# A change to a kernel

A Trainium2 kernel in Tile. Each change is traced through the code before it is run; then its result is given, and at the end why.

## The inputs

From the reference program:

~~~python
D_MODEL = 1024
BATCH = 1
SEQ = 256
DEPTH = 1
HEAD_DIM = 64
N_HEADS_A = 8
DILATED_PATTERNS = ((128, 1), (512, 4), (2048, 16))
N_HEADS_B = 4
DIFF_V_DIM = 2 * HEAD_DIM
WIDTH_A = N_HEADS_A * HEAD_DIM
WIDTH_B = N_HEADS_B * DIFF_V_DIM
N_ALIBI_HEADS = N_HEADS_A + N_HEADS_B
ALIBI_IDX_A = (0, 1, 3, 4, 6, 7, 9, 10)
ALIBI_IDX_B = (2, 5, 8, 11)
IN_SIZES = (WIDTH_A, WIDTH_A, WIDTH_A,
            N_HEADS_B * 2 * HEAD_DIM, N_HEADS_B * 2 * HEAD_DIM, WIDTH_B,
            D_MODEL, D_MODEL)
IN_TOTAL = sum(IN_SIZES)
Q_BLOCK = 128
MASK_VALUE = -1e30
N_EXPERTS = 32
TOP_K = 4
D_EXPERT = D_MODEL
SWIGLU_ALPHA = 1.702
SWIGLU_LIMIT = 7.0
MOE_BLOCK = 256
LN_EPS = 1e-5
SUBLN_EPS = 1e-5
DEEPNORM_ALPHA = (2.0 * DEPTH) ** 0.25
DEEPNORM_BETA = (8.0 * DEPTH) ** -0.25
kernel_name = "hybrid_dilated_diffattn_moe_encoder"
_drawn_inputs = setup_inputs
def setup_inputs(seed: int = 0) -> dict:
    key = jax.random.key(seed)
    ks = jax.random.split(key, 24)
    f32 = jnp.float32
    def nrm(k, shape, scale):
        return jax.random.normal(k, shape, f32) * scale
    col_scale = np.ones((IN_TOTAL,), np.float32)
    offs = np.concatenate([[0], np.cumsum(IN_SIZES)])
    col_scale[offs[2]:offs[3]] = DEEPNORM_BETA
    col_scale[offs[5]:offs[6]] = DEEPNORM_BETA
    return {
        "x": jax.random.normal(ks[0], (BATCH, SEQ, D_MODEL), f32),
        "w_in": nrm(ks[1], (DEPTH, D_MODEL, IN_TOTAL), D_MODEL ** -0.5) * jnp.asarray(col_scale),
        "b_in": nrm(ks[2], (DEPTH, IN_TOTAL), 0.01),
        "lambda_q1": nrm(ks[3], (DEPTH, HEAD_DIM), 0.1),
        "lambda_k1": nrm(ks[4], (DEPTH, HEAD_DIM), 0.1),
        "lambda_q2": nrm(ks[5], (DEPTH, HEAD_DIM), 0.1),
        "lambda_k2": nrm(ks[6], (DEPTH, HEAD_DIM), 0.1),
        "subln_g": 1.0 + nrm(ks[7], (DEPTH, DIFF_V_DIM), 0.02),
        "w_proj_a": nrm(ks[8], (DEPTH, WIDTH_A, D_MODEL), WIDTH_A ** -0.5),
        "w_proj_b": nrm(ks[9], (DEPTH, WIDTH_B, D_MODEL), WIDTH_B ** -0.5),
        "w_out": nrm(ks[10], (DEPTH, D_MODEL, D_MODEL), D_MODEL ** -0.5 * DEEPNORM_BETA),
        "b_out": nrm(ks[11], (DEPTH, D_MODEL), 0.01),
        "ln1_g": 1.0 + nrm(ks[12], (DEPTH, D_MODEL), 0.02),
        "ln1_b": nrm(ks[13], (DEPTH, D_MODEL), 0.02),
        "w_router": nrm(ks[14], (DEPTH, D_MODEL, N_EXPERTS), D_MODEL ** -0.5),
        "b_router": nrm(ks[15], (DEPTH, N_EXPERTS), 0.01),
        "w_up": nrm(ks[16], (DEPTH, N_EXPERTS, D_MODEL, 2 * D_EXPERT), D_MODEL ** -0.5),
        "b_up": nrm(ks[17], (DEPTH, N_EXPERTS, 2 * D_EXPERT), 0.01),
        "w_down": nrm(ks[18], (DEPTH, N_EXPERTS, D_EXPERT, D_MODEL), D_EXPERT ** -0.5 * DEEPNORM_BETA),
        "b_down": nrm(ks[19], (DEPTH, N_EXPERTS, D_MODEL), 0.01),
        "ln2_g": 1.0 + nrm(ks[20], (DEPTH, D_MODEL), 0.02),
        "ln2_b": nrm(ks[21], (DEPTH, D_MODEL), 0.02),
    }
def setup_inputs(seed=0):
    import zlib
    import numpy as np
    out = dict(_drawn_inputs(seed))
    spreads = {}
    factors = {'lambda_q1': 4.454,
     'lambda_k1': 3.542,
     'lambda_q2': 41.794,
     'subln_g': 6.367,
     'b_out': 4.079,
     'b_router': 4.124,
     'b_up': 8.0,
     'b_down': 8.0,
     'ln2_g': 8.695,
     'ln2_b': 8.113}
    for name, (base, spread) in spreads.items():
        noise = np.random.default_rng([zlib.crc32(name.encode()), seed]).standard_normal(out[name].shape)
        drawn = base * np.exp(spread * noise) if base else spread * noise
        out[name] = __import__('jax').numpy.asarray(drawn.astype(out[name].dtype))
    for name, factor in factors.items():
        out[name] = (out[name] * factor).astype(out[name].dtype)
    return out
~~~

## The kernel

This version passes the check below. Parts that the changes do not touch are left out, as marked.

~~~python
import math
from contextlib import ExitStack
import numpy as np
import concourse.bass as bass
import concourse.tile as tile
from concourse import mybir
from concourse._compat import with_exitstack
F32 = mybir.dt.float32
F32R = mybir.dt.float32r
BF16 = mybir.dt.bfloat16
I32 = mybir.dt.int32
AF = mybir.ActivationFunctionType
ALU = mybir.AluOpType
PSUM = bass.MemoryType.PSUM
DRAM = bass.MemoryType.DRAM
P = 128
D = 1024
T = 256
NT = T // P
KD = D // P
NE = 32
TOPK = 4
CAP = 64
HD = 64
FE = 1024
ALPHA = 2.0 ** 0.25
LAM0 = 0.8 - 0.6 * math.exp(0.0)
EPS = 1e-5
LIMIT = 7.0
SWA = 1.702
BIG = 3.0e38
SLOPES = (2.0 ** (-8.0 * np.arange(1, 13) / 12.0)).astype(np.float32)
IDX_A = (0, 1, 3, 4, 6, 7, 9, 10)
IDX_B = (2, 5, 8, 11)
C_ID, C_TRI, C_IO, C_DIST, C_NLC = 0, 128, 256, 384, 896
C_SEL = 1408
C_ALL = 1440
def constants():
    c = np.zeros((P, C_ALL), np.float32)
    p = np.arange(P)
    c[:, C_ID:C_ID + P] = np.eye(P)
    c[:, C_TRI:C_TRI + P] = (p[:, None] < p[None, :])
    c[:, C_IO:C_IO + P] = (p % CAP + 1)[None, :]
    c[:, C_SEL:] = (p[:, None] % NE == np.arange(NE)[None, :])
    t = np.arange(T)
    d = np.abs(t[:, None] - t[None, :])
    n = (d <= 64).astype(int) + (d % 4 == 0) + (d % 16 == 0)
    nlc = np.where(n > 0, -np.log(np.maximum(n, 1)), 1e30)
    for tt in range(NT):
        c[:, C_DIST + tt * T:C_DIST + (tt + 1) * T] = d[tt * P:(tt + 1) * P]
        c[:, C_NLC + tt * T:C_NLC + (tt + 1) * T] = nlc[tt * P:(tt + 1) * P]
    return c
def bcast(ap, n, inner):
    return bass.AP(tensor=ap.tensor, offset=ap.offset, ap=[[0, n], [1, inner]])
@with_exitstack
def encoder(ctx, tc, x, xt, w_mix, b_in, lam, b_out, ln1b, cols, b_r, w_ex, b_up, b_dn,
            cst, out):
    nc = tc.nc
    V, S, G, PE = nc.vector, nc.scalar, nc.gpsimd, nc.tensor
    big = ctx.enter_context(tc.tile_pool(name="big", bufs=1))
    const = ctx.enter_context(tc.tile_pool(name="const", bufs=1))
    small = ctx.enter_context(tc.tile_pool(name="small", bufs=2))
    moe = ctx.enter_context(tc.tile_pool(name="moe", bufs=1))
    SLOTS = ("a0", "a1", "a2", "qa", "qb", "tab", "v", "pt", "p", "gbc", "oa", "ob", "ga", "bup", "gb", "s1", "s2", "s0", "w0", "w1",
             "x0", "x1")
    def slot(n, dt=F32):
        return big.tile([P, 2048], dt, name=f"r_{n}", tag=f"r_{n}")
    def part(t, lo, n, a):
        return t[:, lo:lo + n].rearrange("p (a b) -> p a b", a=a)
    ident = const.tile([P, P], F32, name="ident")
    io1 = const.tile([P, P], F32, name="io1")
    ones = const.tile([P, P], F32, name="ones")
    V.memset(ones, 1.0)
    epsc = const.tile([P, 1], F32, name="epsc")
    V.memset(epsc, EPS)
    sel = const.tile([P, NE], BF16, name="sel")
    bupp = const.tile([P, 2 * FE], BF16, name="bupp")
    x1 = const.tile([P, NT, D], F32, name="x1")
    posm = const.tile([P, NT, NE], F32, name="posm")
    gat = const.tile([P, NT, NE], F32, name="gat")
    gatT = const.tile([NE + 1, NT, P], F32, name="gatT")
    cnti = const.tile([P, NE + 1], I32, name="cnti")
    here = {}
    stream = [("g", 0), ("u", 0)]
    for e in range(NE):
        stream += [(("g", e + 1), ("d", e), ("u", e + 1)), (("d", e),)][e == NE - 1]
    stream = [(b, e, m) for b, e in stream for m in range(4)]
    LAST = [SLOTS[(stream.index(("u", NE - 2, 0)) + i) % len(SLOTS)] for i in range(2)]
    def load():
        n = len(here)
        b, e, m = stream[n]
        r = slot(SLOTS[n % len(SLOTS)])
        here[b, e, m] = part(r, 0, 2048, 2)
        c = 1024 if n == len(stream) - 1 else 2048
        for i in range(0, 2048, c):
            nc.sync.dma_start(r[:, i:i + c], w_ex[e, 4 * "gud".index(b) + m, :, i:i + c])
    def weights(b, e):
        while (b, e, 3) not in here:
            load()
        return lambda k: here[b, e, k // 2][:, k % 2]
    with ExitStack() as c1:
        c1.enter_context(tc.manual_schedule())
        psm = c1.enter_context(tc.tile_pool(name="psm", bufs=4, space=PSUM))
        pss = c1.enter_context(tc.tile_pool(name="pss", bufs=1, space=PSUM))
        pst = c1.enter_context(tc.tile_pool(name="pst", bufs=2, space=PSUM))
        xraw = x1.rearrange("p a (c t) -> p (a c) t", t=T)
        xtv = xt.rearrange("(k p) t -> p k t", p=P)
        sl = [slot(n) for n in ("s0", "s1", "s2")]
        slabs = {}
        def load_slab(n, c=2048):
            slabs[n] = sl[n % 3]
            for i in range(0, 2048, c):
                nc.sync.dma_start(slabs[n][:, i:i + c], w_mix[n, :, i:i + c])
        slabs[0] = sl[0]
        for k in range(0, 4, 2):
            nc.sync.dma_start(xraw[:, k:k + 2], xtv[:, k:k + 2])
            nc.sync.dma_start(slabs[0][:, k * 512:(k + 2) * 512], w_mix[0, :, k * 512:(k + 2) * 512])
        nc.sync.dma_start(xraw[:, 4:], xtv[:, 4:])
        bcol = const.tile([P, 73], F32, name="bcol")
        S.dma_start(bcol, cols[:, 0:73])
        load_slab(1)
        v = part(slot("v"), 0, 2048, NT)
        tb = slot("tab")
        dist, nlc, vbc = (part(tb, a, b, NT) for a, b in ((0, 512), (512, 512), (1024, 1024)))
        nc.sync.dma_start(vbc[:, 0], bcast(b_in[1024:1536], P, 512))
        load_slab(2)
        xs2 = [part(slot(n, F32R), 0, 2048, 4) for n in ("x0", "x1")]
        xhl = [xs2[k // 4][:, k % 4] for k in range(KD)]
        nbq = const.tile([P, 41], F32, name="nbq")
        V.tensor_scalar(nbq, bcol[:, :41], -0.125, None, op0=ALU.mult)
        g08 = const.tile([P, 1], F32, name="g08")
        V.tensor_scalar(g08, bcol[:, 40:41], 1.0 - LAM0, None, op0=ALU.mult)
        ws = [slot("w0", F32R), slot("w1", F32R)]
        pieces_in = {}
        def split(n):
            m, i = n // 4, n % 4
            src = slabs[m][:, i * 512:(i + 1) * 512]
            w = ws[n // 2 % 2][:, n % 2 * 1024:n % 2 * 1024 + 1024]
            h, l = w[:, :512], w[:, 512:]
            if m in (2, 3, 8, 9):
                S.activation(h, src, AF.Copy, scale=-0.125)
                V.scalar_tensor_tensor(l, src, -0.125, h.bitcast(F32), op0=ALU.mult, op1=ALU.subtract)
            else:
                S.copy(h, src)
                (G if i == 3 and m or i == 1 and 0 < m < 18 else V).tensor_sub(l, src, h.bitcast(F32))
            pieces_in[n] = w
            if i == 3 and m + 3 < 28:
                load_slab(m + 3)
        hooks = {}
        def at(n, f, *a):
            hooks.setdefault(n, []).append((f, a))
        def next_piece(n):
            if n + 3 < 28 * 4:
                split(n + 3)
            for f, a in hooks.pop(n - 1, ()):
                f(*a)
            return pieces_in.pop(n)
        def products_f(os, n):
            for i in range(4):
                w = next_piece(n + i)
                for j in range(2):
                    for a in range(2):
                        x2 = xhl[2 * i + a]
                        h, l = (w[:, b + a * 256 + j * P:b + a * 256 + (j + 1) * P] for b in (0, 512))
                        if i == 3 and a == 1:
                            PE.matmul(os[j][:, :T], l, x2[:, :T], start=False, stop=False)
                            PE.matmul(os[j], h, x2, start=False, stop=True)
                        else:
                            PE.matmul(os[j], h, x2, start=i == 0 and a == 0, stop=False)
                            PE.matmul(os[j][:, :T], l, x2[:, :T], start=False, stop=False)
        def products_t(os, n, data, ks, last):
            for i, k in enumerate(ks):
                w = next_piece(n + i)
                for tt in range(NT):
                    h, l = data(k, tt)
                    PE.matmul(os[tt], h, w[:, :512], start=k == 0, stop=False)
                    PE.matmul(os[tt], h, w[:, 512:], start=False, stop=False)
                    PE.matmul(os[tt], l, w[:, :512], start=False, stop=k == last)
        def products_q(o, w, i, tt):
            for a in range(2):
                k = 2 * i + a
                (h, l), wh, wl = merged(k, tt), w[:, a * 256:(a + 1) * 256], w[:, 512 + a * 256:512 + (a + 1) * 256]
                PE.matmul(o, h, wh, start=k == 0, stop=False)
                PE.matmul(o, h, wl, start=False, stop=False)
                PE.matmul(o, l, wh, start=False, stop=k == KD - 1)
        def banks():
            return [psm.tile([P, 512], F32, name="pt", tag="mm") for _ in range(2)]
        qk = [part(slot(n), 0, 2048, 8) for n in ("qa", "qb")]
        gates = [part(slot(n), 0, 2048, NT) for n in ("ga", "gb")]
        gbc = slot("gbc")
        def x_of(k, tt):
            return xhl[k][:, tt * P:(tt + 1) * P], xhl[k][:, T + tt * P:T + (tt + 1) * P]
        def unit(n):
            b, c, u = n // 6, n // 2 % 3, n % 2
            pt = banks()
            if n >= 12 or c == 0:
                products_t(pt, 4 * n, x_of, range(KD), KD - 1)
            else:
                products_f(pt, 4 * n)
            for i in range(2):
# ... lines 201 to 206 left out
                elif c == 0:
                    V.tensor_add(v[:, i, b * 512:b * 512 + 512], pt[i], vbc[:, b])
                else:
                    f = 12 * b + 4 * (c - 1) + 2 * u + i
                    o = qk[b][:, 4 * (c - 1) + 2 * u + i]
                    S.activation(o, pt[i][:, :T], AF.Identity, bias=(bcol if c == 2 else nbq)[:, f:f + 1], scale=1.0)
                    V.tensor_add(o, pt[i][:, T:], o)
        rp, rt = slot("p"), slot("pt")
        ps_ = [part(rp, i * 512, 512, NT) for i in range(4)]
        pTs = [part(rt, i * 512, 512, NT) for i in range(2)]
        tabs_ = [part(rt, 1024 + i * 512, 512, NT) for i in range(2)]
        count = {}
        def turn(name, ts):
            count[name] = count.get(name, -1) + 1
            return ts[count[name] % len(ts)]
        oT = [part(slot(n, F32R), 0, 2048, 8) for n in ("oa", "ob")]
        ob = moe.tile([P, 4, T], F32, name="ob", tag="xe1")
        def table(head, masked):
            t = turn("tab", tabs_)
            if masked:
                S.activation(t, dist, AF.Copy, scale=float(SLOPES[head]))
                G.tensor_add(t, t, nlc)
            else:
                S.activation(t, dist, AF.Copy, scale=float(SLOPES[head]))
            return t
        def softmaxes(b, c, tabs):
            sc = pss.tile([P, 2, NT, T], F32, name="sc")
            for tt in range(NT):
                for j in range(2):
                    js = slice(j * HD, (j + 1) * HD)
                    PE.matmul(sc[:, j, tt], qk[b][js, c, tt * P:(tt + 1) * P], qk[b][js, 4 + c], start=True, stop=True)
            nm = small.tile([P, 4], F32, name="nm")
            z = small.tile([P, 4], F32, name="z")
            ps = []
            for j in range(2):
                p = turn("p", ps_)
                for tt in range(NT):
                    i = 2 * j + tt
                    s = moe.tile([P, T], F32, name="s", tag=("gc", "sg", "at", "y2")[i])
# ... lines 246 to 249 left out
            rz = small.tile([P, 4], F32, name="rz")
# ... lines 251 to 253 left out
        def transposed(p, e):
            tp = pst.tile([P, NT, T], F32, name="pt", tag="tp")
            for st in range(NT):
                for tt in range(NT):
                    PE.transpose(tp[:, st, tt * P:(tt + 1) * P], p[:, tt, st * P:(st + 1) * P], ident)
            t = turn("pT", pTs)
            (S.copy if e is S else V.tensor_copy)(t, tp)
            return t
        def scaled_a(hp):
            ps, rz = held[0, hp]
            for j in range(2):
                V.tensor_scalar(ps[j][:, 0], ps[j][:, 0], rz[:, 2 * j:2 * j + 1], None, op0=ALU.mult)
                S.activation(ps[j][:, 1], ps[j][:, 1], AF.Copy, scale=rz[:, 2 * j + 1:2 * j + 2])
        def turned_a(hp):
            held[0, hp] = [transposed(p, e) for p, e in zip(held[0, hp][0], (S, V))]
        def values_a(hp):
            pts = held.pop((0, hp))
            pv = psm.tile([P, 512], F32, name="pv", tag="mm")[:, :T]
            for st in range(NT):
                for j in range(2):
                    c = (2 * hp + j) * HD
                    PE.matmul(pv[j * HD:(j + 1) * HD], v[:, st, c:c + HD], pts[j][:, st], start=st == 0,
                              stop=st == NT - 1)
            S.copy(oT[0][:, hp], pv)
            V.tensor_sub(oT[0][:, 4 + hp], pv, oT[0][:, hp].bitcast(F32))
        def scaled_b(h):
            (p1, p2), rz = held[1, h]
            nl2 = small.tile([P, 2], F32, name="nl2")
            V.tensor_scalar(nl2, rz[:, 2:4], nlam, None, op0=ALU.mult)
            for tt in range(NT):
                S.activation(p2[:, tt], p2[:, tt], AF.Copy, scale=nl2[:, tt:tt + 1])
                V.scalar_tensor_tensor(p1[:, tt], p1[:, tt], rz[:, tt:tt + 1], p2[:, tt], op0=ALU.mult, op1=ALU.add)
        def turned_b(h):
            held[1, h] = transposed(held[1, h][0][0], S)
        def values_b(h):
            dT = held.pop((1, h))
            pv = psm.tile([P, 512], F32, name="pv", tag="mm")[:, :T]
            c = 512 + h * P
            for st in range(NT):
                PE.matmul(pv, v[:, st, c:c + P], dT[:, st], start=st == 0, stop=st == NT - 1)
            S.copy(ob[:, h], pv)
        def squares_b():
            sq = part(rp, 0, 1024, 4)
            ms = pst.tile([P, 512], F32, name="pt", tag="tp")
            for h in range(4):
                S.activation(sq[:, h], ob[:, h], AF.Square)
                for tt in range(NT):
                    i = 2 * h + tt
                    PE.matmul(ms[:, i:i + 1], sq[:, h, tt * P:(tt + 1) * P], ones[:, 0:1], start=True, stop=True)
            S.activation(rq, ms[:, 0:8], AF.Sqrt, bias=epsc, scale=1.0 / P)
            V.reciprocal(rq, rq)
        def subln_b():
            rb = pss.tile([P, 8, P], F32, name="sc")
            for i in range(8):
                PE.matmul(rb[:, i], rq[:, i:i + 1].to_broadcast([P, P]), ident, start=True, stop=True)
            for h in range(4):
                V.scalar_tensor_tensor(ob[:, h], ob[:, h], g08, rb[:, 2 * h:2 * h + 2].rearrange("p a b -> p (a b)"),
                                       op0=ALU.mult, op1=ALU.mult)
        def parts_b():
            S.copy(oT[1][:, 0:4], ob)
            V.tensor_sub(oT[1][:, 4:8], ob, oT[1][:, 0:4].bitcast(F32))
        rq = small.tile([P, 8], F32, name="rq")
        lamt = moe.tile([P, 4, HD], F32, name="lamt", tag="oh", bufs=2)
        wr = moe.tile([P, KD, NE], F32, name="wr", tag="ot", bufs=2)
        trif = moe.tile([P, P], F32, name="trif", tag="ot", bufs=2)
        brr = small.tile([1, NE], F32, name="brr")
        def small_loads():
            nc.sync.dma_start(tb[:, 0:1024], cst[:, C_DIST:C_DIST + 1024])
            nc.sync.dma_start(ident, cst[:, C_ID:C_ID + P])
            nc.sync.dma_start(vbc[:, 1], bcast(b_in[2560:3072], P, 512))
            nc.sync.dma_start(lamt.rearrange("p a b -> p (a b)"), bcast(lam, P, 4 * HD))
        def more_loads():
            nc.sync.dma_start(wr.rearrange("p a b -> p (a b)"), cols[:, 73:73 + KD * NE])
            nc.sync.dma_start(brr, b_r[None, :])
            nc.sync.dma_start(trif, cst[:, C_TRI:C_TRI + P])
            nc.sync.dma_start(io1, cst[:, C_IO:C_IO + P])
            nc.sync.dma_start(sums, cst[:, C_SEL:])
        def x_loads():
            for tt in range(NT):
                nc.sync.dma_start(xs[:, tt], x[tt * P:(tt + 1) * P])
            nc.sync.dma_start(bo, bcast(b_out, P, D))
        def gate_rows():
            nc.sync.dma_start(gbc, bcast(b_in[3072:5120], P, 2048))
        def lambdas():
            lp = moe.tile([P, 2, HD], F32, name="lp", tag="og")
            V.tensor_mul(lp, lamt[:, 0:2], lamt[:, 2:4])
            ls = small.tile([P, 2], F32, name="ls")
            V.tensor_reduce(ls, lp, axis=mybir.AxisListType.X, op=ALU.add)
            le = small.tile([P, 2], F32, name="le")
            S.activation(le, ls, AF.Exp)
            V.tensor_sub(nlam, le[:, 1:2], le[:, 0:1])
            V.tensor_scalar(nlam, nlam, -LAM0, None, op0=ALU.add)
# ... lines 346 to 360 left out
        def bias_op():
            if bias_ops:
                bias_ops.pop(0)()
        xs = x1
        bo = moe.tile([P, D], F32, name="bo", tag="xe0")
        def residual_in(tt):
            V.scalar_tensor_tensor(xs[:, tt], xs[:, tt], ALPHA, bo, op0=ALU.mult, op1=ALU.add)
        def sigmoids(br, c):
            g = gates[br][:, :, c:c + 512]
            S.activation(g, g, AF.Sigmoid)
        wrg = moe.tile([P, KD, NE], F32, name="wrg", tag="oh", bufs=2)
        sums = const.tile([P, NE], F32, name="sums")
        lgb = const.tile([1, NE], F32, name="lgb")
        csm = const.tile([P, NE], F32, name="csm")
        lgbb = const.tile([P, NE], F32, name="lgbb")
        ones16 = const.tile([P, P], BF16, name="ones16")
        tri16 = const.tile([P, P], BF16, name="tri16")
        def router_parts(i):
# ... lines 379 to 382 left out
            elif i == 1:
                pl = pst.tile([P, 512], F32, name="pt", tag="tp")
# ... lines 385 to 392 left out
            else:
                pl = pst.tile([P, 512], F32, name="pt", tag="tp")
                PE.matmul(pl[:, 64:64 + NE], ones[0:1], lgb, start=True, stop=True)
                V.tensor_copy(lgbb, pl[:, 64:64 + NE])
        nlam = const.tile([P, 1], F32, name="nlam")
        def x_parts(k):
            q, xr = slice(k % 4, k % 4 + 2), xraw[:, k:k + 2]
            S.copy(xs2[k // 4][:, q, :T], xr)
            V.tensor_sub(xs2[k // 4][:, q, T:], xr, xs2[k // 4][:, q, :T].bitcast(F32))
        dummy = small.tile([P, 1], F32, name="dummy")
        tables = {}
        def tables_a(hp):
            tables[0, hp] = [table(IDX_A[2 * hp + j], True) for j in range(2)]
        def table_b(h):
            tables[1, h] = [table(IDX_B[h], False)] * 2
        def scores(b, c):
            softmaxes(b, c, tables.pop((b, c)))
# ... lines 410 to 447 left out
        def merged(k, tt):
            return mh[:, k, tt * P:(tt + 1) * P], ml[:, k, tt * P:(tt + 1) * P]
        def merge(h, br):
            pt = banks()
            products_t(pt, 80 + 8 * h + 4 * br, lambda k, tt: (oT[br][:, k, tt * P:(tt + 1) * P],
                                                              oT[br][:, 4 + k, tt * P:(tt + 1) * P]), range(4), 3)
            for tt in range(NT):
                c = slice(h * 512, (h + 1) * 512)
                g = gates[br][:, tt, c]
                V.tensor_mul(g, pt[tt], g)
                if br:
                    V.tensor_add(g, g, gates[0][:, tt, c])
        def merged_turned(h, tts):
            for tt in tts:
                tp = pst.tile([P, 4, P], F32, name="pt", tag="tp")
                for k in range(4):
                    PE.transpose(tp[:, k], gates[1][:, tt, (4 * h + k) * P:(4 * h + k + 1) * P], ident)
                o = slice(4 * h, 4 * h + 4), slice(tt * P, (tt + 1) * P)
                S.copy(mh[:, o[0], o[1]], tp)
                V.tensor_sub(ml[:, o[0], o[1]], tp, mh[:, o[0], o[1]].bitcast(F32))
# ... lines 468 to 474 left out
        st = const.tile([P, NT, 4, 6], F32, name="st")
        lgq = pss.tile([P, NT, 512], F32, name="lgq", tag="sc")
        lgp = lgq[:, :, P:P + NE]
        lq = moe.tile([P, NT, P], F32, name="lq", tag="og")
        def turned_x(u, tt, xT):
            tp = pst.tile([P, 2, P], F32, name="pt", tag="tp")
            for j in range(2):
                PE.transpose(tp[:, j], xs[:, tt, (2 * u + j) * P:(2 * u + j + 1) * P], ident)
            S.copy(xT[:, tt], tp)
        def logits(u, tt, xT):
            for j in range(2):
                k = 2 * u + j
                g = slice(k % 4 * NE, (k % 4 + 1) * NE)
                if u < 3:
                    PE.matmul(lgq[g, tt, :P], wrg[:, k], xT[:, tt, j], start=k < 4, stop=k >= 2)
                else:
                    PE.matmul(lgp[:, tt], xT[:, tt, j], wrg[:, k], start=False, stop=j == 1)
        def summed(u, tt, py):
            xq = xs[:, tt, u * 256:(u + 1) * 256]
            V.tensor_add(xq, py[tt], xq)
            V.bn_stats(st[:, tt, u], xq)
        mv = small.tile([P, NT, 2], F32, name="mv")
        rs = small.tile([P, NT], F32, name="rs")
        ri = small.tile([P, NT], F32, name="ri")
        nmr = small.tile([P, NT], F32, name="nmr")
        lg = const.tile([P, NT, NE], F32, name="lg")
        top = const.tile([P, NT, 8], F32, name="top")
        nv1 = small.tile([P, NT], F32, name="nv1")
        rep = const.tile([P, NT, NE], F32, name="rep")
        ex = const.tile([P, NT, NE], F32, name="ex")
        s16 = const.tile([P, NT, NE], BF16, name="s16")
        zs = small.tile([P, NT], F32, name="zs")
        V.memset(top, BIG)
        def stats(tt):
            V.bn_aggr(mv[:, tt], st[:, tt].rearrange("p a b -> p (a b)"))
            S.activation(rs[:, tt:tt + 1], mv[:, tt, 1:2], AF.Sqrt, bias=epsc, scale=1.0)
            V.reciprocal(ri[:, tt:tt + 1], rs[:, tt:tt + 1])
        def normed(tt):
            t = slice(tt, tt + 1)
            V.scalar_tensor_tensor(nmr[:, t], mv[:, tt, 0:1], -1.0, ri[:, t], op0=ALU.mult, op1=ALU.mult)
            for q in range(2):
                c = slice(q * 512, (q + 1) * 512)
                S.activation(x1[:, tt, c], xs[:, tt, c], AF.Identity, bias=nmr[:, t], scale=ri[:, t])
        def largest(tt):
            V.scalar_tensor_tensor(lg[:, tt], lgp[:, tt], ri[:, tt:tt + 1], lgbb, op0=ALU.mult, op1=ALU.add)
            t8 = small.tile([P, 8], F32, name="t8")
            V.max(t8, lg[:, tt])
            V.tensor_copy(top[:, tt, :TOPK], t8[:, :TOPK])
            V.match_replace(rep[:, tt], top[:, tt], lg[:, tt], -BIG)
            V.tensor_scalar(s16[:, tt], rep[:, tt], -1e38, None, op0=ALU.is_lt)
        xTs = [moe.tile([P, NT, 2, P], F32, name="xT", tag=t) for t in ("gc", "sg", "at", "y2")]
        def both(f, u):
            for tt in range(NT):
                f(u, tt, xTs[u])
        def logit_sums():
            for tt in range(NT):
                PE.matmul(lgp[:, tt], lq[:, tt], sums, start=True, stop=False)
# ... lines 532 to 535 left out
        py = banks()
# ... lines 537 to 540 left out
        py = banks()
# ... lines 542 to 545 left out
        for tt in range(NT):
            summed(2, tt, [p[:, :256] for p in py])
        py = [p[:, :256] for p in banks()]
        pieces = [next_piece(108 + i) for i in range(4)]
        def quarter(tt, i):
            products_q(py[tt], pieces[i], i, tt)
# ... lines 552 to 556 left out
        for tt in range(NT):
# ... lines 558 to 570 left out
        spare = psm.tile([P, 512], F32, name="pt", tag="mm")
        def spare_products(n):
            for _ in range(n):
                PE.matmul(spare[:, :P], ident, ident, start=True, stop=True)
# ... lines 575 to 583 left out
        rk = pst.tile([P, 512], F32, name="pt", tag="tp")
        for tt in range(NT):
# ... lines 586 to 593 left out
    def onehot(pos):
        oh = moe.tile([P, NT, 2, CAP], F32, name="oh", tag="oh", bufs=2)
        sh = [P, NT, 2, CAP]
        V.tensor_tensor(oh, io1[:, :].rearrange("p (a b) -> p a b", a=2)[:, None].to_broadcast(sh),
                        pos[:, :, :, None].to_broadcast(sh), op=ALU.is_equal)
        return oh
    def gather_half(ps, oh, xe, h, tag="m", also=None):
        px = ps.tile([P, 4, P], F32, name="px", tag=tag)
# ... lines 602 to 612 left out
    def gates_of(ps, oh, i, g):
        sh = [P, NT, 2, CAP]
        og = moe.tile([P, NT, 2, CAP], F32, name="og", tag="og")
        V.tensor_mul(og, oh[:, :, i:i + 1].to_broadcast(sh), g[:, :, None, None].to_broadcast(sh))
        po = ps.tile([P, NT, P], F32, name="po", tag="m")
        for tt in range(NT):
            PE.transpose(po[:, tt], og[:, tt].rearrange("p a b -> p (a b)"), ident)
        ot = moe.tile([P, NT, P], F32, name="ot", tag="ot", bufs=2)
        V.tensor_copy(ot, po)
        return ot
    def up(ps, tag, xe, i, w, bias, o, hooks=()):
        pu = ps.tile([P, 512], F32, name="p" + tag)
        hooks = dict(hooks)
        for h in range(2):
            bias(pu[h * CAP:(h + 1) * CAP], o + h * 512)
        for k in range(KD):
            for h in range(2):
                PE.matmul(pu[h * CAP:(h + 1) * CAP], xe[:, k, i * CAP:(i + 1) * CAP],
                          w(k)[:, h * 512:(h + 1) * 512], start=False, stop=k == KD - 1)
            if k in hooks:
                hooks[k]()
        return pu
    def gate(pg):
        gc = moe.tile([P, 512], F32, name="gc", tag="gc")
        V.tensor_scalar(gc, pg, LIMIT, None, op0=ALU.min)
        sg = moe.tile([P, 512], F32, name="sg", tag="sg")
        S.activation(sg, gc, AF.Sigmoid, scale=SWA)
        V.tensor_mul(sg, sg, gc)
        return sg
    def glu(pu, sg):
        uc = moe.tile([P, 512], F32, name="uc", tag="gc")
        V.tensor_scalar(uc, pu, LIMIT, -LIMIT, op0=ALU.min, op1=ALU.max)
        V.scalar_tensor_tensor(uc, uc, 1.0, sg, op0=ALU.add, op1=ALU.mult)
        return uc
    def turned(ps, a):
        pa = ps.tile([P, 4, P], F32, name="pa", tag="m")
        for j in range(4):
            PE.transpose(pa[:, j], a[:, j * P:(j + 1) * P], ident)
        at = moe.tile([P, 4, P], F32, name="at", tag="at")
        S.copy(at, pa)
        return at
    def down(ps, at, w):
        pd = ps.tile([P, 512], F32, name="pd")
        for k in range(KD):
            for dh in range(2):
                PE.matmul(pd[dh * CAP:(dh + 1) * CAP], at[:, k % 4, k // 4 * CAP:(k // 4 + 1) * CAP],
                          w(k)[:, dh * 512:(dh + 1) * 512], start=k == 0, stop=k == KD - 1)
        y = moe.tile([P, 512], F32, name="y2", tag="y2")
        S.copy(y, pd)
        return y
    def routed(o, tt, dh, ot, y, start, stop):
        q = slice(dh * CAP, (dh + 1) * CAP)
        PE.matmul(o, ot[q, tt], y[q], start=start, stop=stop)
    with ExitStack() as c2:
        acc_ps = c2.enter_context(tc.tile_pool(name="acc_ps", bufs=1, space=PSUM, reuse_waits="tile"))
        ps = c2.enter_context(tc.tile_pool(name="ps", bufs=1, space=PSUM, reuse_waits="tile"))
        acc = [[acc_ps.tile([P, 512], F32, name=f"acc{tt}{dh}") for dh in range(2)] for tt in range(NT)]
        ordered = ExitStack()
        ordered.enter_context(tc.manual_schedule())
        def softmax4():
            V.tensor_scalar(nv1, top[:, :, 0], -1.0, None, op0=ALU.mult)
            for tt in range(NT):
                S.activation(ex[:, tt], lg[:, tt], AF.Exp, bias=nv1[:, tt:tt + 1], scale=1.0)
            V.tensor_mul(ex, ex, s16)
            V.tensor_reduce(zs, ex, axis=mybir.AxisListType.X, op=ALU.add)
            S.activation(dummy, zs[:, 0:1], AF.Sigmoid)
            V.reciprocal(zs, zs)
            V.tensor_mul(gat, ex, zs[:, :, None].to_broadcast([P, NT, NE]))
        def counts():
            ct = ps.tile([P, NE], F32, name="ct", tag="m")
            for tt in range(NT):
                PE.matmul(ct, ones16, s16[:, tt], start=tt == 0, stop=tt == NT - 1)
            cnt = const.tile([P, NE + 1], F32, name="cnt")
            V.tensor_copy(cnt[:, :NE], ct)
            V.tensor_reduce(cnt[:, NE:], cnt[:, :NE], axis=mybir.AxisListType.X, op=ALU.max)
            V.tensor_copy(cnti, cnt)
        V.memset(gatT[NE:NE + 1], ALPHA)
        def bias_rows(dh):
            bdn = moe.tile([NE + 1, 512], F32, name="bdn", tag="y")
            S.dma_start(bdn[:NE], b_dn[:, dh * 512:(dh + 1) * 512])
            S.dma_start(bdn[NE:], ln1b[None, dh * 512:(dh + 1) * 512])
            return bdn
        def turned_gates():
            gt = ps.tile([P, T], F32, name="gt", tag="m")
            for tt in range(NT):
                PE.transpose(gt[:NE, tt * P:(tt + 1) * P], gat[:, tt], ident)
            V.tensor_copy(gatT[:NE], gt[:NE].rearrange("e (a b) -> e a b", a=NT))
        def down_biases(dh, bdn):
            for tt in range(NT):
                PE.matmul(acc[tt][dh], gatT[:, tt], bdn, start=False, stop=False)
        def spread(c, m):
            pr = ps.tile([P, 512], F32, name="pr", tag="m")
            for k in range(4):
                PE.matmul(pr[:, k * P:(k + 1) * P], bcol[:, c + k:c + k + 1].to_broadcast([P, P]), m, start=True, stop=True)
            return pr
        def residual(dh):
            ai = moe.tile([P, P], F32, name="ai", tag="og")
            V.tensor_scalar(ai, ident, ALPHA, None, op0=ALU.mult)
            pr = spread(41 + 4 * dh, ai)
            for tt in range(NT):
                xg = moe.tile([P, 512], F32, name="xg", tag="y")
                V.tensor_mul(xg, x1[:, tt, dh * 512:(dh + 1) * 512], pr)
                PE.matmul(acc[tt][dh], ident, xg, start=False, stop=False)
        def bias_of(e):
            def bias(o, c):
                PE.matmul(o, sel[:, e:e + 1].to_broadcast([P, CAP]), bupp[:, c:c + 512], start=True, stop=False)
            return bias
        xes, ohs, ots, ys, acts = {}, {}, {}, {}, {}
        def prepare(q):
            ohs[q] = onehot(posm[:, :, 2 * q:2 * q + 2])
            xes[q] = moe.tile([P, KD, P], F32, name="xe", tag=f"xe{q % 2}")
        def gate_of(e, hooks=()):
            acts[e] = gate(up(ps, "g", xes[e // 2], e % 2, weights("g", e), bias_of(e), 0, hooks))
        def up_of(e, hooks=()):
            acts[e] = glu(up(ps, "u", xes[e // 2], e % 2, weights("u", e), bias_of(e), FE, hooks), acts[e])
        def turn_of(e):
            acts[e] = turned(ps, acts[e])
        def down_of(e):
            ys[e] = down(ps, acts.pop(e), weights("d", e))
        def gates_for(e):
            ots[e] = gates_of(ps, ohs[e // 2], e % 2, gat[:, :, e])
        def combine(e):
            ot, y = ots.pop(e), ys.pop(e)
            for tt in range(NT):
                for dh in range(2):
                    routed(acc[tt][dh], tt, dh, ot, y, e == 0, e == NE - 1)
        prepare(0)
        gather_half(ps, ohs[0], xes[0], 0, "m", V)
        def rest_of_first():
            gather_half(ps, ohs[0], xes[0], 1, "pd", V)
            softmax4()
        gate_of(0, {3: rest_of_first})
        up_of(0, {1: counts, 4: lambda: gates_for(0)})
        for e in range(NE):
            n = e + 1
            nq = n // 2 + 1
            more = n % 2 and nq < NE // 2
            def first(n=n, nq=nq):
                prepare(nq)
                gather_half(ps, ohs[nq], xes[nq], 0)
            if n < NE:
                hooks = {5: lambda e=e: turn_of(e)}
                if more:
                    hooks[1] = first
                if n == NE - 1:
                    rows2, fo = (part(slot(n), 0, 2048, 2) for n in LAST)
                    def rows(j, dh):
                        S.copy(rows2[:, j, dh * 512:(dh + 1) * 512], spread(57 + 8 * j + 4 * dh, ident))
                    for k, a in zip((1, 2, 3, 4), ((0, 0), (0, 1), (1, 0), (1, 1))):
                        hooks[k] = lambda a=a: rows(*a)
                gate_of(n, hooks)
            else:
                S.activation(dummy, ots[e][:, 0, 0:1], AF.Sqrt, bias=epsc, scale=0.0)
                turn_of(e)
            down_of(e)
            if n < NE:
                hooks = {2: lambda e=e: combine(e), 6: lambda n=n: gates_for(n)}
                if more:
                    hooks[4] = lambda nq=nq: gather_half(ps, ohs[nq], xes[nq], 1)
                up_of(n, hooks)
            if e in (9, 11):
                bdn = bias_rows((e - 9) // 2)
            if e == 9:
                turned_gates()
            if e in (10, 12):
                down_biases((e - 10) // 2, bdn)
            if e in (17, 19):
                residual((e - 17) // 2)
            if e == 3:
                most = nc.values_load(cnti[0:1, NE:NE + 1], min_val=0, max_val=T)
        combine(NE - 1)
        def final(h):
            ms = small.tile([P, NT, 2], F32, name="ms2")
            rr = small.tile([P, NT], F32, name="rr2")
            rs = small.tile([P, NT], F32, name="rs2")
            nm = small.tile([P, 1], F32, name="nm2")
            sts = [small.tile([P, 2, 6], F32, name=f"st2{tt}") for tt in range(NT)]
            def stats(tt, i):
                V.bn_stats(sts[tt][:, i], h[tt][i])
            def root(tt):
                V.bn_aggr(ms[:, tt], sts[tt].rearrange("p a b -> p (a b)"))
                S.activation(rr[:, tt:tt + 1], ms[:, tt, 1:2], AF.Sqrt, bias=epsc, scale=1.0)
            def block(tt, i):
                c = slice(i * 512, (i + 1) * 512)
                o, r = fo[:, tt, c], rs[:, tt:tt + 1]
                if (tt, i) == (0, 1):
                    S.activation(o, h[tt][i], AF.Identity, bias=nm, scale=r)
                    G.tensor_mul(o, o, rows2[:, 0, c])
                    G.tensor_add(o, o, rows2[:, 1, c])
                else:
                    V.scalar_tensor_tensor(o, h[tt][i], ms[:, tt, 0:1], rows2[:, 0, c], op0=ALU.subtract, op1=ALU.mult)
                    V.scalar_tensor_tensor(o, o, r, rows2[:, 1, c], op0=ALU.mult, op1=ALU.add)
                ((S if (tt, i) == (0, 1) else nc.sync)).dma_start(out[tt * P:(tt + 1) * P, c], o)
            stats(0, 0)
            stats(0, 1)
            root(0)
            stats(1, 0)
            V.reciprocal(rs[:, 0:1], rr[:, 0:1])
            V.scalar_tensor_tensor(nm, ms[:, 0, 0:1], -1.0, rs[:, 0:1], op0=ALU.mult, op1=ALU.mult)
            stats(1, 1)
            root(1)
            V.reciprocal(rs[:, 1:2], rr[:, 1:2])
            for b in ((0, 0), (1, 0), (1, 1), (0, 1)):
                block(*b)
        final(acc)
        ordered.close()
        with tc.If(most > CAP), ExitStack() as c3:
            dr = c3.enter_context(tc.tile_pool(name="dr", bufs=1, space=DRAM))
            hs = part(slot(SLOTS[0]), 0, 2048, NT)
            for tt in range(NT):
                for i in range(2):
                    V.tensor_copy(hs[:, tt, i * 512:(i + 1) * 512], acc[tt][i])
            pg = part(slot(SLOTS[1]), 0, 2 * NE * NT, NE)
            for tt in range(NT):
                V.tensor_copy(pg[:, :, tt], posm[:, tt])
                V.tensor_copy(pg[:, :, NT + tt], gat[:, tt])
            pgd = dr.tile([P, NE, 2 * NT], F32, name="pgd")
            nc.sync.dma_start(pgd, pg)
            with tc.For_i(0, NE, 1) as e:
                n = nc.values_load(cnti[0:1, bass.ds(e, 1)], min_val=0, max_val=T)
                with tc.If(n > CAP):
                    ws = {}
                    names = iter([n for n in SLOTS[2:] if n not in LAST])
                    for m in range(12):
                        r = slot(next(names))
                        ws["gud"[m // 4], m % 4] = part(r, 0, 2048, 2)
                        nc.sync.dma_start(r, w_ex[bass.ds(e, 1), m].rearrange("a p n -> p (a n)"))
                    r2 = slot(next(names))
                    rc = slot(next(names))
                    bt = r2[0:1]
                    nc.sync.dma_start(bt, b_up[bass.ds(e, 1)])
                    pc = rc[:, 0:2 * NT]
                    nc.sync.dma_start(pc, pgd[:, bass.ds(e, 1)].rearrange("p a c -> p (a c)"))
                    def bias(o, c):
                        PE.matmul(o, ones[0:1, :CAP], bt[:, c:c + 512], start=True, stop=False)
                    for m, b0 in enumerate((CAP, 3 * CAP)):
                        with tc.If(n > b0):
                            pos = small.tile([P, NT, 2], F32, name="pos")
                            for i in range(2):
                                V.tensor_scalar(pos[:, :, i], pc[:, :NT], float(-b0 - i * CAP), None, op0=ALU.add)
                            oh = onehot(pos)
                            xe = moe.tile([P, KD, P], F32, name="xe", tag="xe0")
                            for h in range(2):
                                gather_half(ps, oh, xe, h)
                            for i in range(2):
                                w = lambda b: lambda k: ws[b, k // 2][:, k % 2]
                                ot = gates_of(ps, oh, i, pc[:, NT:])
                                sg = gate(up(ps, "g", xe, i, w("g"), bias, 0))
                                a = glu(up(ps, "u", xe, i, w("u"), bias, FE), sg)
                                y = down(ps, turned(ps, a), w("d"))
                                for tt in range(NT):
                                    for dh in range(2):
                                        pc2 = ps.tile([P, 512], F32, name="pc2", tag="m")
                                        routed(pc2, tt, dh, ot, y, True, True)
                                        hv = hs[:, tt, dh * 512:(dh + 1) * 512]
                                        V.tensor_add(hv, hv, pc2)
            final([[hs[:, tt, i * 512:(i + 1) * 512] for i in range(2)] for tt in range(NT)])
_INS = ["x", "xt", "w_mix", "b_in", "lam", "b_out", "ln1_b", "cols",
        "b_router", "w_ex", "b_up", "b_down", "cst"]
def kernel(**inputs):
    import concourse.bacc as bacc
    from concourse.bass_utils import run_bass_kernel_spmd
    a = {k: np.asarray(v)[0] for k, v in inputs.items()}
    a["xt"] = np.ascontiguousarray(a["x"].T)
    a["lam"] = np.concatenate([a["lambda_q1"], a["lambda_q2"], a["lambda_k1"], a["lambda_k2"]])
    rows = np.concatenate([a[k] for k in ("b_in", "subln_g", "ln1_g", "ln1_b", "ln2_g", "ln2_b")]).reshape(-1, P)
    wr = a["w_router"].reshape(KD, P, NE).transpose(1, 0, 2).reshape(P, KD * NE)
    a["cols"] = np.concatenate([rows.T, wr], axis=1)
    a["cst"] = constants()
    def tiles(w, r0, rows, columns):
        w = w[r0:r0 + rows * P].reshape(rows, P, -1, columns).transpose(2, 1, 0, 3)
        return w.reshape(-1, P, 2048)
    def wide(w):
        h = [tiles(w, r, 4, 512) for r in range(0, len(w), 512)]
        return np.stack(h, axis=1).reshape(-1, P, 2048)
    wi = a["w_in"]
    a["w_mix"] = np.concatenate(
        [wide(wi[:, 1024:1536]), tiles(wi[:, :1024], 0, KD, 256), wide(wi[:, 2560:3072]), tiles(wi[:, 1536:2560], 0, KD, 256)]
        + [wide(wi[:, 3072:])]
        + [wide(a[w][:, h * 512:(h + 1) * 512]) for h in range(2) for w in ("w_proj_a", "w_proj_b")]
        + [wide(a["w_out"][:, :512]), tiles(a["w_out"][:, 512:], 0, KD, 256)])
    up = a["w_up"].reshape(NE, 4, 2, P, 2, FE).transpose(0, 4, 1, 3, 2, 5).reshape(NE, 8, P, 2048)
    dn = a["w_down"].reshape(NE, 4, 2, P, D).transpose(0, 1, 3, 2, 4).reshape(NE, 4, P, 2048)
    a["w_ex"] = np.concatenate([up, dn], axis=1)
    nc = bacc.Bacc("TRN2", target_bir_lowering=False, num_devices=1, dynamic_dma_scratch_size=4096)
    arrays, args = {}, []
    for name in _INS:
        v = np.ascontiguousarray(a[name])
        arrays["in_" + name] = v
        args.append(nc.dram_tensor("in_" + name, v.shape, mybir.dt.from_np(v.dtype), kind="ExternalInput").ap())
    o = nc.dram_tensor("out_0", (T, D), F32, kind="ExternalOutput").ap()
    with tile.TileContext(nc) as tc:
        encoder(tc, *args, o)
    r = run_bass_kernel_spmd(nc, [arrays], core_ids=[0])
    return r.results[0]["out_0"].reshape(1, T, D)
~~~

## The check

Each version is built for the chip and then run in the instruction-level simulator with its race detector on. The run must end, and the outputs must be finite and agree with the reference within bounds. A version can fail by a data race, a semaphore race, a deadlock, NaN or inf, wrong values, a read of memory that it has not written, or a refusal by the build. The simulator fills memory that was never written with NaN and refuses most reads of bytes that still belong to an earlier tile. Tile gives a tile its slot at its first write; tiles of one tag take their slots in the order in which the code first writes them, while other ready work may be reordered; a deadlock over slots is found when the kernel is built. The race detector takes semaphore waits and drains, with what follows from them, as order. Queue order serves between TensorE's matmuls and transposes, except in the row-tile case below; on another engine it does not order a compute instruction's write after an earlier compute instruction's read, whatever the distance. It also counts as data races, when nothing orders them, two engines on one PSUM bank and 32-partition quadrant, reads included; two matmuls from different row tiles of one tiling mode into one bank and quadrant; and two Pool instructions in which different Q7 cores both read or both write the same 16 partitions, the cores being counted from each operand's start partition. A wait on an engine's compute instruction covers its earlier compute instructions. Most reads of SBUF or PSUM bytes last written under another tensor's name are refused, padding included.

## Change 1, to the kernel above

~~~diff
--- before.py
+++ after.py
@@ -53,7 +53,7 @@
 def bcast(ap, n, inner):
     return bass.AP(tensor=ap.tensor, offset=ap.offset, ap=[[0, n], [1, inner]])
 @with_exitstack
-def encoder(ctx, tc, x, xt, w_mix, b_in, lam, b_out, ln1b, cols, b_r, w_ex, b_up, b_dn,
+def encoder(ctx, tc, x, xt, w_mix, b_in, lam, b_out, ln1b, ln2g, ln2b, cols, b_r, w_ex, w_last, b_up, b_dn,
             cst, out):
     nc = tc.nc
     V, S, G, PE = nc.vector, nc.scalar, nc.gpsimd, nc.tensor
@@ -92,8 +92,9 @@
         r = slot(SLOTS[n % len(SLOTS)])
         here[b, e, m] = part(r, 0, 2048, 2)
         c = 1024 if n == len(stream) - 1 else 2048
+        src = w_last[m] if (b, e) == ("d", NE - 1) else w_ex[e, 4 * "gud".index(b) + m]
         for i in range(0, 2048, c):
-            nc.sync.dma_start(r[:, i:i + c], w_ex[e, 4 * "gud".index(b) + m, :, i:i + c])
+            nc.sync.dma_start(r[:, i:i + c], src[:, i:i + c])
     def weights(b, e):
         while (b, e, 3) not in here:
             load()
@@ -756,6 +757,9 @@
                     hooks[1] = first
                 if n == NE - 1:
                     rows2, fo = (part(slot(n), 0, 2048, 2) for n in LAST)
+                    gb2 = moe.tile([2, 512], F32, name="gb2", tag="y")
+                    for j, r in enumerate((ln2g, ln2b)):
+                        S.dma_start(gb2[j:j + 1], r[None, 0:512])
                     def rows(j, dh):
                         S.copy(rows2[:, j, dh * 512:(dh + 1) * 512], spread(57 + 8 * j + 4 * dh, ident))
                     for k, a in zip((1, 2, 3, 4), ((0, 0), (0, 1), (1, 0), (1, 1))):
@@ -764,7 +768,8 @@
             else:
                 S.activation(dummy, ots[e][:, 0, 0:1], AF.Sqrt, bias=epsc, scale=0.0)
                 turn_of(e)
-            down_of(e)
+            if e < NE - 1:
+                down_of(e)
             if n < NE:
                 hooks = {2: lambda e=e: combine(e), 6: lambda n=n: gates_for(n)}
                 if more:
@@ -780,42 +785,86 @@
                 residual((e - 17) // 2)
             if e == 3:
                 most = nc.values_load(cnti[0:1, NE:NE + 1], min_val=0, max_val=T)
-        combine(NE - 1)
+        at, ot = acts.pop(NE - 1), ots.pop(NE - 1)
+        weights("d", NE - 1)
+        pds = [ps.tile([P, 256], F32, name="pd2", tag=t) for t in ("pd", "pg")]
+        sts = [small.tile([P, 2, 6], F32, name=f"st2{tt}") for tt in range(NT)]
+        hg = moe.tile([P, NT, 512], F32, name="hg", tag="xe0")
+        def last_products(dh, ks):
+            for k in ks:
+                w = part(here["d", NE - 1, 2 * dh + k // 4].rearrange("p a b -> p (a b)"), 0, 2048, 4)
+                for h in range(2):
+                    PE.matmul(pds[dh][h * CAP:(h + 1) * CAP], at[:, k % 4, k // 4 * CAP:(k // 4 + 1) * CAP],
+                              w[:, k % 4, h * 256:(h + 1) * 256], start=k == 0, stop=k == KD - 1)
+        def last_sums(dh):
+            y = moe.tile([P, 256], F32, name="yl", tag=("y2", "gc")[dh])
+            S.copy(y, pds[dh])
+            for tt in range(NT):
+                for h in range(2):
+                    q = slice(h * CAP, (h + 1) * CAP)
+                    PE.matmul(acc[tt][dh][:, h * 256:(h + 1) * 256], ot[q, tt], y[q], start=False, stop=h == 1)
+        last_products(0, range(KD))
+        last_products(1, range(2))
+        last_sums(0)
+        for tt in range(NT):
+            V.bn_stats(sts[tt][:, 0], acc[tt][0])
+        for tt in range(NT):
+            V.tensor_mul(hg[:, tt], acc[tt][0], rows2[:, 0, :512])
+        last_products(1, range(2, KD))
+        last_sums(1)
+        ms2 = small.tile([P, NT, 2], F32, name="ms2")
+        rr = small.tile([P, NT], F32, name="rr2")
+        rs = small.tile([P, NT], F32, name="rs2")
+        mr = small.tile([P, NT, 2], F32, name="mr2")
+        V.memset(mr, 1.0)
+        mrT = moe.tile([2, NT, P], F32, name="mrT", tag="oh", bufs=2)
+        dg = moe.tile([P, NT, P], F32, name="dg", tag="og")
+        def scales(tt):
+            t = slice(tt, tt + 1)
+            V.bn_stats(sts[tt][:, 1], acc[tt][1])
+            V.bn_aggr(ms2[:, tt], sts[tt].rearrange("p a b -> p (a b)"))
+            S.activation(rr[:, t], ms2[:, tt, 1:2], AF.Sqrt, bias=epsc, scale=1.0)
+        def shifts(tt):
+            t = slice(tt, tt + 1)
+            V.reciprocal(rs[:, t], rr[:, t])
+            V.scalar_tensor_tensor(mr[:, tt, 0:1], ms2[:, tt, 0:1], -1.0, rs[:, t], op0=ALU.mult, op1=ALU.mult)
+            S.activation(dg[:, tt], ident, AF.Copy, scale=rs[:, t])
+            tp = ps.tile([2, P], F32, name="tp2", tag="m")
+            PE.transpose(tp, mr[:, tt], ident)
+            pb = ps.tile([P, 512], F32, name="pb", tag=("pu", "pd")[tt])
+            PE.matmul(pb, dg[:, tt], hg[:, tt], start=True, stop=False)
+            S.copy(mrT[:, tt], tp)
+            PE.matmul(pb, mrT[:, tt], gb2, start=False, stop=True)
+            return pb
+        def second(tt):
+            o, h = fo[:, tt, 512:], acc[tt][1]
+            V.scalar_tensor_tensor(o, h, ms2[:, tt, 0:1], rows2[:, 0, 512:], op0=ALU.subtract, op1=ALU.mult)
+            V.scalar_tensor_tensor(o, o, rs[:, tt:tt + 1], rows2[:, 1, 512:], op0=ALU.mult, op1=ALU.add)
+            nc.sync.dma_start(out[tt * P:(tt + 1) * P, 512:], o)
+        scales(0)
+        scales(1)
+        pbs = [shifts(0), shifts(1)]
+        for tt in range(NT):
+            S.copy(fo[:, tt, :512], pbs[tt])
+            S.dma_start(out[tt * P:(tt + 1) * P, :512], fo[:, tt, :512])
+            second(tt)
+        ordered.close()
         def final(h):
             ms = small.tile([P, NT, 2], F32, name="ms2")
             rr = small.tile([P, NT], F32, name="rr2")
             rs = small.tile([P, NT], F32, name="rs2")
-            nm = small.tile([P, 1], F32, name="nm2")
-            sts = [small.tile([P, 2, 6], F32, name=f"st2{tt}") for tt in range(NT)]
-            def stats(tt, i):
-                V.bn_stats(sts[tt][:, i], h[tt][i])
-            def root(tt):
+            for tt in range(NT):
+                for i in range(2):
+                    V.bn_stats(sts[tt][:, i], h[tt][i])
                 V.bn_aggr(ms[:, tt], sts[tt].rearrange("p a b -> p (a b)"))
                 S.activation(rr[:, tt:tt + 1], ms[:, tt, 1:2], AF.Sqrt, bias=epsc, scale=1.0)
-            def block(tt, i):
-                c = slice(i * 512, (i + 1) * 512)
-                o, r = fo[:, tt, c], rs[:, tt:tt + 1]
-                if (tt, i) == (0, 1):
-                    S.activation(o, h[tt][i], AF.Identity, bias=nm, scale=r)
-                    G.tensor_mul(o, o, rows2[:, 0, c])
-                    G.tensor_add(o, o, rows2[:, 1, c])
-                else:
+                V.reciprocal(rs[:, tt:tt + 1], rr[:, tt:tt + 1])
+                for i in range(2):
+                    c = slice(i * 512, (i + 1) * 512)
+                    o, r = fo[:, tt, c], rs[:, tt:tt + 1]
                     V.scalar_tensor_tensor(o, h[tt][i], ms[:, tt, 0:1], rows2[:, 0, c], op0=ALU.subtract, op1=ALU.mult)
                     V.scalar_tensor_tensor(o, o, r, rows2[:, 1, c], op0=ALU.mult, op1=ALU.add)
-                ((S if (tt, i) == (0, 1) else nc.sync)).dma_start(out[tt * P:(tt + 1) * P, c], o)
-            stats(0, 0)
-            stats(0, 1)
-            root(0)
-            stats(1, 0)
-            V.reciprocal(rs[:, 0:1], rr[:, 0:1])
-            V.scalar_tensor_tensor(nm, ms[:, 0, 0:1], -1.0, rs[:, 0:1], op0=ALU.mult, op1=ALU.mult)
-            stats(1, 1)
-            root(1)
-            V.reciprocal(rs[:, 1:2], rr[:, 1:2])
-            for b in ((0, 0), (1, 0), (1, 1), (0, 1)):
-                block(*b)
-        final(acc)
-        ordered.close()
+                    nc.sync.dma_start(out[tt * P:(tt + 1) * P, c], o)
         with tc.If(most > CAP), ExitStack() as c3:
             dr = c3.enter_context(tc.tile_pool(name="dr", bufs=1, space=DRAM))
             hs = part(slot(SLOTS[0]), 0, 2048, NT)
@@ -867,8 +916,8 @@
                                         hv = hs[:, tt, dh * 512:(dh + 1) * 512]
                                         V.tensor_add(hv, hv, pc2)
             final([[hs[:, tt, i * 512:(i + 1) * 512] for i in range(2)] for tt in range(NT)])
-_INS = ["x", "xt", "w_mix", "b_in", "lam", "b_out", "ln1_b", "cols",
-        "b_router", "w_ex", "b_up", "b_down", "cst"]
+_INS = ["x", "xt", "w_mix", "b_in", "lam", "b_out", "ln1_b", "ln2_g", "ln2_b",
+        "cols", "b_router", "w_ex", "w_last", "b_up", "b_down", "cst"]
 def kernel(**inputs):
     import concourse.bacc as bacc
     from concourse.bass_utils import run_bass_kernel_spmd
@@ -894,6 +943,7 @@
     up = a["w_up"].reshape(NE, 4, 2, P, 2, FE).transpose(0, 4, 1, 3, 2, 5).reshape(NE, 8, P, 2048)
     dn = a["w_down"].reshape(NE, 4, 2, P, D).transpose(0, 1, 3, 2, 4).reshape(NE, 4, P, 2048)
     a["w_ex"] = np.concatenate([up, dn], axis=1)
+    a["w_last"] = wide(a["w_down"][NE - 1])
     nc = bacc.Bacc("TRN2", target_bir_lowering=False, num_devices=1, dynamic_dma_scratch_size=4096)
     arrays, args = {}, []
     for name in _INS:
~~~

### Trace

1. The hunks, in order.
- Signature: adds `ln2g`, `ln2b`, `w_last`.
- `load`: slabs `("d", 31, m)` come from `w_last[m]`.
- At `n == NE - 1`: new `gb2` [2, 512], tag "y", two ScalarE-queue DMAs, one partition each.
- `down_of(31)` is skipped.
- `combine(31)` is replaced: PSUM `pds` [P, 256] on tags "pd" and "pg"; `sts`; `hg` on "xe0"; `yl` on "y2"/"gc"; matmuls into column halves of `acc`; `mr`, `mrT` ("oh"), `dg` ("og"), `tp2` ("m"), `pb` ("pu"/"pd"); output DMAs.
- `final` is simplified and is called only under `tc.If(most > CAP)`.
- Host: `_INS` order, and `w_last = wide(w_down[31])`.

2. Arguments. `_INS` now reads ... `ln1_b, ln2_g, ln2_b, cols, b_router, w_ex, w_last, b_up, b_down, cst`, matching the signature position by position.

3. Layout of `w_last`. `tiles(w, r, 4, 512)` gives [2 column halves, P, 4×512] for rows r..r+511. `wide` stacks r = 0, 512 on axis 1, so slab index = 2·dh + row half, and slab content is [P, k%4, 512]. `last_products` reads slab `2*dh + k//4`, `w[:, k % 4, h*256:...]`. For dh=1, k=5, h=1: slab 3, weight rows 640..767, columns 768..1023. `at[:, 1, 64:128]` is feature block 5, as in `down`. The indices agree. `pds[dh]` partitions h·64.. hold columns dh·512 + h·256.., for 64 slots.

4. `pds` accumulation. `start=k == 0` for h=0 covers partitions 0–63, for h=1 64–127: different quadrants. `pds[0]` and `pds[1]` have different tags, each padded to a bank, so the interleaving of `last_products(1, range(2))` with `last_sums(0)` clears nothing of the other. Tag "pg" is free once `gate` of expert 31 has read it; "pd" once `S.copy(y, pd)` of expert 30 has run.

5. Slots and deadlock. `gb2` takes "y" after the last `xg` (e=19), whose matmul has no later dependence. `hg` takes "xe0" from `xes[14]` (experts 28, 29); experts 30, 31 use "xe1". `yl` "y2" follows `ys[30]`, consumed by `combine(30)` inside `up_of(31)`. `yl` "gc" follows `uc` of expert 31, consumed by `turn_of(31)`. `mrT` on "oh" (two buffers) and `dg` on "og" follow tiles last read in `gates_for(29)` and `gates_for(31)`. `pb` "pd" needs `pds[0]` released by `S.copy(y, pds[0])`, traced earlier. The second `tp2` needs the first released by `S.copy(mrT[:, 0], tp)`, traced before it. No cycle forms. No PSUM tag is new: four `acc` banks plus m, pg, pu, pd make eight.

6. `sts` and `ms2` across the `If`. `sts` is now allocated outside and rewritten within `final`, a write before each read. `ms2`, `rr2`, `rs2` are allocated twice on tags with `bufs=2`, so both fit.

7. `acc` flags. Only `combine(0)` has `start=True`; it writes all 512 columns on 128 partitions, setting every bit. `last_sums` uses `start=False`, so it adds. `stop=h == 1` leaves the matmul into columns 0–255 without `stop`; the Trainium skill, page "PSUM — Partial Sum Buffer", states that on hardware the last-matmul flag has no effect and that hardware allows a synchronised read in mid-group. The values close: slot s appears in both halves of `ot` because `og` broadcasts `oh[:, :, i:i + 1]` over both.

8. Neighbours on TensorE in `last_sums`. The loop `for h in range(2)` has `q = slice(h * CAP, (h + 1) * CAP)` and issues `PE.matmul(acc[tt][dh][:, h * 256:(h + 1) * 256], ot[q, tt], y[q], ...)`.
- dh=0, tt=0, h=0: operands on partitions 0–63, K=64, M=128, output bank `acc00`, columns 0–255, partitions 0–127.
- dh=0, tt=0, h=1: operands on partitions 64–127, K=64, M=128, output bank `acc00`, columns 256–511, partitions 0–127.
- The same pair follows for `acc10`, then `acc01` and `acc11` at dh=1.
The Trainium skill, page "TensorE: Matmul & The Clock Gate", states that the row tile comes from where the operands start, and that matmuls in distinct row groups run concurrently. So the two are row tiles 0 and 64 of one 64-row mode, back to back, into one bank and all four quadrants.

9. Does anything order the pair? In the old `combine`, `routed(acc[tt][dh], tt, dh, ...)` took `q` from `dh`, so each bank was fed by one row tile only. Now `q` follows `h` while the bank follows `dh`. Both matmuls wait for the same `S.copy(y, pds[dh])`, and nothing is traced between them. Their output columns are disjoint, so there is no data dependence, and Tile gives two TensorE instructions queue order only. The Trainium skill, page "PSUM — Partial Sum Buffer", states that different row tiles may not access one bank at once, that software must synchronise them, and that such a pair raises a collision error. The check counts exactly this as a data race. It holds on every schedule, first at dh=0, tt=0.

10. A second instance. `acc[tt][0]` was last written by `combine(30)` from row tile 0; the h=1 matmul comes from row tile 64. Many instructions and a wait on ScalarE's `y` copy, which itself waits on later matmuls of `pds[0]`, lie between, so that pair is ordered. Only the adjacent pair of step 8 is exposed.

11. `shifts`. `V.memset(mr, 1.0)` writes all of `mr`; column 0 becomes −mean·rs. The transpose of [128, 2] gives [2, 128] at partition 0. `pb = dg.T @ hg + mrT.T @ gb2` equals rs·h·g − mean·rs·g + b, the layer norm of the first half. The two `pb` matmuls have K=128 and K=2, both from partition 0: the same start row, in queue order, with a wait on `S.copy(mrT...)` before the second. `gb2` rows 0 and 1 are both written by DMA; `rows2[:, 0, :512]` is written by the `rows` hooks. All operands are fp32 in SBUF.

12. Engines on PSUM. `acc` is read by VectorE only, after the matmuls that write it, one PSUM input per instruction. `pb` and `tp2` are read by ScalarE only. `fo` halves are disjoint, and each output DMA follows its writer as a tracked dependence. The removed GpSimd ops and `nm2` carried no wait that the remaining code needs.

13. `gather_half` is partly left out; no finding rests on it.

14. Weighing. Layout, slots, accumulation bits and the norm arithmetic close. The build has no evident ground for refusal, though the 2-partition transpose and the uneven `stop` are new. The fault that is certain is the pair of matmuls from row tiles 0 and 64 into one `acc` bank in `last_sums(0)`. The forecast is a data race reported there, ahead of any output comparison.

Verdict before the run: it fails with a data race (chance of passing: 10 in 100).

### Result

The version failed with a data race.

~~~text
PsumBankConflict: PSUM bank conflict (core 0): PE WRITE(acc00_1948) and the earlier PE WRITE(acc00_1948) both use PSUM bank 0, partitions 0-31, and nothing orders them: the earlier instruction is PE instruction #3389 and engine PE is only synchronized with PE instructions through #3384. PSUM collision: two Tensor Engine matmuls from different row tiles (stationary operands at SBUF partitions 0 and 64, tiling mode 64x128) write the same PSUM bank quadrant (partitions 0-127 and 0-127) without ordering. The PE array runs different row tiles of one tiling mode concurrently; on trn2 this is NRT error 1004 (PSUM_COLLISION) at 4 or more fp32 columns per matmul and silently wrong sums at 1-2 columns.
Prior Instruction I-5919 :  PE Matmult wait:S[Activation_49]>=470 out=[dt.float32@acc00_1948_set:[[512, 128], [1, 256]]] in=[dt.float32@yl_5917_set:[[256, 64], [1, 256]], dt.float32@ot_5868_set:[[256, 64], [1, 128]]] start_tensor_calc=False stop_tensor_calc=False tile_size=(64, 128) tile_position=(0, 0) 
Current Instruction I-5920 :  PE Matmult out=[dt.float32@acc00_1948_set+256:[[512, 128], [1, 256]]] in=[dt.float32@yl_5917_set+16384:[[256, 64], [1, 256]], dt.float32@ot_5868_set+16384:[[256, 64], [1, 128]]] start_tensor_calc=False stop_tensor_calc=True tile_size=(64, 128) tile_position=(64, 0)  update:S[PE_49]+=6
~~~

## Trying a fix

Steps 8 and 9 found this: I-5919 and I-5920 are the h=0 and h=1 matmuls of `last_sums(0)` at tt=0, row tiles 0 and 64 into `acc00`. A block-diagonal `y` lets one full-height matmul serve each bank without a row-tile pair.

~~~diff
--- before.py
+++ after.py
@@ -798,10 +798,11 @@
                               w[:, k % 4, h * 256:(h + 1) * 256], start=k == 0, stop=k == KD - 1)
         def last_sums(dh):
-            y = moe.tile([P, 256], F32, name="yl", tag=("y2", "gc")[dh])
-            S.copy(y, pds[dh])
-            for tt in range(NT):
-                for h in range(2):
-                    q = slice(h * CAP, (h + 1) * CAP)
-                    PE.matmul(acc[tt][dh][:, h * 256:(h + 1) * 256], ot[q, tt], y[q], start=False, stop=h == 1)
+            y = moe.tile([P, 512], F32, name="yl", tag=("y2", "gc")[dh])
+            V.memset(y, 0.0)
+            for h in range(2):
+                q = slice(h * CAP, (h + 1) * CAP)
+                S.copy(y[q, h * 256:(h + 1) * 256], pds[dh][q])
+            for tt in range(NT):
+                PE.matmul(acc[tt][dh], ot[:, tt], y, start=False, stop=True)
         last_products(0, range(KD))
         last_products(1, range(2))
~~~

Each `acc` bank now gets one K=128 matmul. Partitions 0-63 add only columns 0-255, partitions 64-127 only columns 256-511; the memset supplies finite zeros elsewhere. `yl` grows to 512 columns, the width the tags "y2" and "gc" already hold. The memset and two copies are tracked writes, with no slot cycle. The remaining risk is a fault in the new normalization tail that the collision hid, but its counts and layouts close. Chance of passing: 83 in 100.

The patched version passed the check.

The pass confirms that the pair is gone and that the block-diagonal values agree with the reference; the patched version was not run on a chip. The patch cures the fault: each bank gets a single matmul and no wait is added between row tiles. It gives up the 64-row tiling of `last_sums` and the 256-column `yl`, and adds one `V.memset` and one more `S.copy` per half, which the matmuls now wait for.

## Why change 1 failed

The rule is that matmuls from different row tiles of one tiling mode may not write one bank and quadrant unless software orders them, disjoint columns included. It comes from the message and the Trainium skill, page "PSUM — Partial Sum Buffer". Before the change, `routed` took `q` from `dh`, the index of the bank, so neighbouring row tiles wrote different banks.

A chip would be harmed too (not run): that page gives error 1004 from 4 fp32 columns per matmul, and these write 256.

The trace in hindsight. Steps 8 and 9 decided it, and the message confirms them. The failing run settles step 14's doubt about the build, which refused neither the transpose into `tp2` nor `stop=h == 1`. The pass of the patched version bears out the layout, slots and norm arithmetic of steps 3, 5 and 11, which the patch leaves in place. The values of the failing `last_sums` were never compared. No step rested on left-out lines.

To carry over. When a change splits matmuls over operand slices that start at different partitions, list the row tile and the PSUM bank of each pair that has no wait between its two matmuls that covers the first, adjacent or not. Two row tiles of one tiling mode into one bank and quadrant need a wait or an explicit drain between them, even at disjoint columns.
